# A change to a kernel

A Trainium2 kernel in raw Bass. Each change is traced through the code before it is run; then its result is given, and at the end why.

## The inputs

From the reference program:

~~~python
D_MODEL = 1024
BATCH = 1
SEQ = 256
DEPTH = 1
DEC_BATCH = 1
DEC_SEQ = 64
PAST_LEN = 512
CHUNK = 64
N_META = 16
N_HEADS = 8
N_KV = 2
Q_PER_KV = N_HEADS // N_KV
HEAD_DIM = 64
D_ATTN = N_HEADS * HEAD_DIM
D_KV = N_KV * HEAD_DIM
WINDOW = 128
WIN_CHUNKS = WINDOW // CHUNK
ROPE_DIM = HEAD_DIM // 4
ROPE_THETA = 500000.0
D_RNN = D_MODEL
N_RNN_BLOCKS = 8
RNN_BLOCK = D_RNN // N_RNN_BLOCKS
CONV_W = 4
LRU_C = 8.0
N_GROUPS = 4
EXPERTS_PER_GROUP = 4
N_EXPERTS = N_GROUPS * EXPERTS_PER_GROUP
TOP_K_INNER = 2
D_EXPERT = 512
ALPHA = (2 * DEPTH) ** 0.25
BETA = (8 * DEPTH) ** -0.25
LN_EPS = 1e-5
D_IN = D_ATTN + 2 * D_KV + 2 * D_RNN + 2 * D_MODEL
IN_SPLITS = (D_ATTN, D_ATTN + D_KV, D_ATTN + 2 * D_KV, D_ATTN + 2 * D_KV + D_RNN, D_ATTN + 2 * D_KV + 2 * D_RNN)
kernel_name = 'hybrid_swa_sink_rglru_hmoe_stream_step'
~~~

The reference program's inputs, by name, type and shape:

~~~text
x_prompt: float32 [1, 256, 1024]
x_sample: float32 [1, 64, 1024]
cache_meta_k: float32 [1, 1, 16, 2, 64]
cache_meta_v: float32 [1, 1, 16, 2, 64]
cache_win_k: float32 [1, 1, 128, 2, 64]
cache_win_v: float32 [1, 1, 128, 2, 64]
state_conv: float32 [1, 1, 3, 1024]
state_h: float32 [1, 1, 1024]
meta_tokens: float32 [16, 1024]
ln_in_g: float32 [1024]
ln_in_b: float32 [1024]
w_in: float32 [1, 1024, 4864]
b_gate: float32 [1, 2048]
attn_sinks: float32 [1, 8]
conv_w: float32 [1, 4, 1024]
conv_b: float32 [1, 1024]
w_rg_a: float32 [1, 8, 128, 128]
b_rg_a: float32 [1, 1024]
w_rg_x: float32 [1, 8, 128, 128]
b_rg_x: float32 [1, 1024]
lru_lambda: float32 [1, 1024]
w_branch_attn: float32 [1, 512, 1024]
w_branch_rnn: float32 [1, 1024, 1024]
w_out: float32 [1, 1024, 1024]
ln1_g: float32 [1, 1024]
ln1_b: float32 [1, 1024]
w_group: float32 [1, 1024, 4]
b_group: float32 [1, 4]
w_router: float32 [1, 1024, 4, 4]
b_router: float32 [1, 4, 4]
w_gate: float32 [1, 16, 1024, 512]
w_up: float32 [1, 16, 1024, 512]
w_down: float32 [1, 16, 512, 1024]
ln2_g: float32 [1, 1024]
ln2_b: float32 [1, 1024]
~~~

## The kernel

This version passes the check below. Parts that the changes do not touch are left out, as marked.

~~~python
from contextlib import ExitStack
import numpy as np
# ... lines 3 to 8 stand in the diff
AX_X = mybir.AxisListType.X
P = 128
D = 1024
KD = D // P
SEQ, DEC, META = 256, 64, 16
NTOK = SEQ + DEC
NALL = NTOK + META
CHUNK, WIN = 64, 128
NH, NKV, HD = 8, 2, 64
# ... lines 18 to 24 left out
QKV = (NH + 2 * NKV) * HD
# ... lines 26 to 29 left out
FE = 512
KF = FE // P
TILE_ROWS = (128, 128, DEC + META)
# ... lines 33 to 37 left out
FIRST, REST = 64, 32
CAP = FIRST + REST
LEVELS = NTOK // CAP
NOV = 2 * NTOK // (CAP + 1)
NITEM = NE + NOV
# ... lines 43 to 51 stand in the diff
def const_layout():
    cols, at = {}, 0
    for name, n in (("ident", P), ("before", P), ("ones", P), ("cos", 3 * HALF), ("sin", 3 * HALF),
                    ("iota_cap", CAP), ("iota_item", NITEM), ("iota_ov", NOV), ("expert", NE),
                    ("level", LEVELS), ("tie", 4), ("token", 3), ("valid", 3), ("eps", 1)):
        cols[name] = (at, at + n)
# ... lines 58 to 95 left out
class Ring:
    def __init__(self, banks, full, free, names):
        self.banks, self.full, self.free = banks, full, free
        self.index = {n: i for i, n in enumerate(names)}
# ... lines 100 to 105 left out
    def claim(self, eng, name):
        _, free, n = self.sems(name)
        if n >= 1:
            eng.wait_ge(free, n)
        return self.bank(name)
    def arrived(self, eng, name):
        full, _, n = self.sems(name)
        eng.wait_ge(full, n + 1)
        return self.bank(name)
    def emptied(self, eng, name):
        _, free, n = self.sems(name)
        eng.wait_ge(free, n + 1)
    def f_full(self, name):
        return self.sems(name)[0]
    def f_free(self, name):
        return self.sems(name)[1]
class Steps:
    def __init__(self, eng, sem):
        self.eng, self.sem, self.n = eng, sem, 0
# ... lines 125 to 130 left out
def wait_past(eng, sem, n):
    if not (isinstance(n, int) and n == 0):
        eng.wait_ge(sem, n)
CHUNKS = 5
def chunk_keys(c):
    lo = max(0, (c - 2) * CHUNK)
    hi = (c + 1) * CHUNK
    return lo, hi, lo % P
def chunk_blocks(c):
    if c == 4:
        return [(0, P), (P, DEC + META)]
    lo, hi, off = chunk_keys(c)
    out, at, end = [], 0, off + hi - lo
    while at < end:
        out.append((at, min(P, end - at)))
        at += P
    return out + [(end, META)]
def pe_fills():
# ... lines 149 to 155 stand in the diff
    for c in range(KD):
        m += [("r", c), ("i", c)]
    gr = iter(range(KD))
    for c in range(CHUNKS + 1):
        if c < CHUNKS:
            s += [("S", c, g) for g in range(4)]
        if c >= 1:
            m += [("PT", c - 1, b) for b in range(len(chunk_blocks(c - 1)))]
        for _ in range(GR_AFTER[c]):
# ... lines 165 to 172 stand in the diff
    s += ["logits", "ranks", "index"]
    return m, s
OUT_ORDER = (("out", 0), ("out", 1), ("z1T", 0), ("out", 2), ("z1T", 1), ("z1T", 2))
GR_AFTER = [3, 1, 1, 1, 1, 1]
GELU_AT = [c for c in range(CHUNKS) if sum(GR_AFTER[:c]) < 4 <= sum(GR_AFTER[:c + 1])]
def build(nc, t, outs):
    (y_prompt, y_sample, meta_k, meta_v, win_k, win_v, conv_p, h_p, new_k, new_v, conv_s, h_s) = outs
    with ExitStack() as ctx:
        def sb(name, shape, dt=F32):
            return ctx.enter_context(nc.sbuf_tensor(name, shape, dt))
# ... lines 183 to 188 stand in the diff
        const = sb("const", [P, NCONST])
        small = sb("small", [P, 900])
        index_i = sb("index_i", [P, NITEM], I32)
        slot_i = sb("slot_i", [P, 2, 3], I32)
        ctrl_i = sb("ctrl_i", [P, NWORD], I32)
        class Area:
            def __init__(self, tensor, base, end):
                self.t, self.at, self.end = tensor, base, end
            def take(self, *dims):
                n = int(np.prod(dims))
                ap = self.t[:, self.at:self.at + n]
                self.at += n
                assert self.at <= self.end, (self.at, self.end)
                if len(dims) == 2:
                    ap = ap.rearrange("p (a b) -> p a b", b=dims[1])
                if len(dims) == 3:
                    ap = ap.rearrange("p (a b c) -> p a b c", b=dims[1], c=dims[2])
                return ap
# ... lines 207 to 218 stand in the diff
        xpad = scr.take(KD, XPAD)
        xc = scr.take(KD, TW)
        dec = scr.take(KD, TW)
        inp = scr.take(KD, TW)
        gate_i = scr.take(KD, TW)
# ... lines 224 to 232 stand in the diff
        w_down = [slots[:, i * EXP + 2 * KD * FE:(i + 1) * EXP].rearrange("p (k f) -> p k f", f=D)
# ... lines 234 to 240 stand in the diff
        z1T = rnnT
        ea = Area(work, 3 * D, NWORK)
        xg = [ea.take(D) for _ in range(3)]
# ... lines 244 to 248 left out
        mtmp = [[gb[:, i, NTOK * w:NTOK * w + NTOK] for w in range(2)] for i in range(2)]
# ... lines 250 to 261 left out
        hbg = sm.take(2 * KD)
# ... lines 263 to 288 left out
        M = Ring(banks[0:4], [sem(f"m_full{i}") for i in range(4)], [sem(f"m_free{i}") for i in range(4)], names_m)
        S = Ring(banks[4:8], [sem(f"s_full{i}") for i in range(4)], [sem(f"s_free{i}") for i in range(4)], names_s)
        TB, HB, TH, YB, BB = banks[0:2], banks[2:5], banks[5], banks[6], banks[7]
        z1_dram = nc.dram_tensor("z1_rows", [NTOK, D], F32, kind="Internal")
        y_dram = nc.dram_tensor("expert_rows", [NITEM * CAP, D], F32, kind="Internal")
# ... lines 294 to 297 left out
        vec_in = sem("vec_in")
        sink_in = sem("sink_in")
# ... lines 300 to 306 stand in the diff
        rows_ready = sem("rows_ready")
        scaled = sem("scaled")
# ... lines 309 to 314 stand in the diff
        exp_made = sem("exp_made")
        prob_ready = sem("prob_ready")
        gelu_sq, gelu_cube, gelu_tanh, gelu_done = [sem(f"gelu_{n}") for n in ("sq", "cube", "tanh", "done")]
        rnn_made = sem("rnn_made")
        tail_staged = sem("tail_staged")
        merge_made = sem("merge_made")
# ... lines 321 to 330 left out
        g_in = [sem(f"gate_in{i}") for i in range(3)]
        u_in = [sem(f"up_in{i}") for i in range(3)]
        d_in = [sem(f"down_in{i}") for i in range(3)]
# ... lines 334 to 352 left out
        def unit_consumed(eng, u):
            if u < U_XR:
                M.arrived(eng, ("qkv", 2, u))
            elif u < U_RG:
                M.arrived(eng, ("xr", 2 * (u - U_XR) + 1))
            elif u == U_RG:
                M.arrived(eng, ("i", KD - 1))
            elif u < U_MERGE:
                M.arrived(eng, ("gr", 2 * (u - U_GR) + 1))
            elif u < U_OUT:
# ... lines 363 to 373 stand in the diff
            w_in = t["w_in"][0].rearrange("(k p) n -> p k n", p=P)
            w_pa, w_pr, w_o = t["w_branch_attn"][0], t["w_branch_rnn"][0], t["w_out"][0]
            xp, xs = t["x_prompt"][0], t["x_sample"][0]
            sp.dma_start(rows[:, 0, :], xp[0:P, :]).then_inc(x_in[0], 16)
            sp.dma_start(const[:], t["const"]).then_inc(const_in, 16)
            sp.dma_start(rows[:, 1, :], xp[P:2 * P, :]).then_inc(x_in[1], 16)
# ... lines 380 to 388 stand in the diff
                    sp.dma_start(half[:, 0], t["w_rg_a"][0].rearrange("n c e -> c n e")).then_inc(done, 16)
                    sp.dma_start(half[:, 1], t["w_rg_x"][0].rearrange("n c e -> c n e")).then_inc(done, 16)
                elif u < U_MERGE:
                    col = 256 * u if u < U_RG else C_GR + 256 * (u - U_GR)
                    sp.dma_start(wide, w_in[:, :, col:col + 256]).then_inc(done, 16)
                elif u < U_OUT:
                    mp, kind = divmod(u - U_MERGE, 4)
                    cols = slice(256 * mp, 256 * mp + 256)
                    if kind < 2:
                        col = C_GL + D * kind + 256 * mp
                        sp.dma_start(wide, w_in[:, :, col:col + 256]).then_inc(done, 16)
                    elif kind == 2:
                        for g in range(NKV):
                            src = w_pa[256 * g:256 * g + 256, cols].rearrange("(c d) n -> d c n", d=HD)
                            sp.dma_start(wide[HD * g:HD * g + HD, 0:4], src).then_inc(done, 16)
                    else:
                        sp.dma_start(wide, w_pr[:, cols].rearrange("(k p) n -> p k n", p=P)).then_inc(done, 16)
                else:
                    c = 256 * (u - U_OUT)
                    sp.dma_start(wide, w_o[:, c:c + 256].rearrange("(k p) n -> p k n", p=P)).then_inc(done, 16)
            def load_hidden(e, s):
                src = (t["w_gate"][0, e:e + 1], t["w_up"][0, e:e + 1]) if isinstance(e, int) else \
                    (t["w_gate"][0, bass.ds(e, 1)], t["w_up"][0, bass.ds(e, 1)])
                sp.dma_start(w_gate[s], src[0].rearrange("o (k p) f -> p (o k) f", p=P)).then_inc(g_in[s], 16)
                sp.dma_start(w_up[s], src[1].rearrange("o (k p) f -> p (o k) f", p=P)).then_inc(u_in[s], 16)
            def load_down(e, s):
                src = t["w_down"][0, e:e + 1] if isinstance(e, int) else t["w_down"][0, bass.ds(e, 1)]
                sp.dma_start(w_down[s], src.rearrange("o (k p) f -> p (o k) f", p=P)).then_inc(d_in[s], 16)
# ... lines 417 to 435 stand in the diff
                for s in range(3):
                    i = 3 * n + s
                    sp.wait_ge(hta_full, i - 2)
                    load_hidden(i, s)
                    sp.wait_ge(ya_full, i - 2)
                    load_down(i, s)
            sp.wait_ge(hta_full, NE - 3)
            load_hidden(NE - 1, 0)
            sp.wait_ge(ya_full, NE - 3)
            load_down(NE - 1, 0)
            sp.wait_ge(ctrl_done, 1)
            count = sp.value_load(ctrl_i[0:1, W_COUNT:W_COUNT + 1], min_val=0, max_val=NOV)
            with sp.If(count > 0):
                with sp.Fori(0, count) as v:
                    sp.wait_ge(ya_full, v + NE)
# ... lines 451 to 459 left out
        def _(pool):
            for name, key, spec in (("conv_w", "conv_w", "j (c p) -> (j c) p"), ("state_conv", "state_conv", "j (c p) -> (j c) p")):
                a, b = VEC[name]
                src = t[key][0] if name == "conv_w" else t[key][0, 0]
# ... lines 464 to 470 left out
            for h in range(2):
                src = t["attn_sinks"][0].rearrange("(c h) -> h c", h=2)[h:h + 1, :].to_broadcast([HD, 4])
# ... lines 473 to 541 left out
        def _(pe):
            pe.wait_ge(const_in, 16)
            def transpose_rows(kind, j, n):
                for h in range(2):
                    b = S.claim(pe, (kind, j, h))
                    for k in range(4):
# ... lines 548 to 553 stand in the diff
                transpose_rows("zT", j, n)
            for j in range(3):
# ... lines 556 to 573 stand in the diff
                b = M.claim(pe, name)
                o = (c % 2) * P
                n = rhs(0).shape[-1]
                for k in range(kk):
# ... lines 578 to 584 stand in the diff
                b = M.claim(pe, ("QT", j))
                for c in range(4):
                    mm = nc.tensor.transpose(b[:, c * P:c * P + n], qkv[0:n, j, c * P:c * P + P], ident[0:n, 0:n])
                mm.then_inc(M.f_full(("QT", j)), 1)
            b = M.claim(pe, "KT")
            for j in range(3):
                n = TILE_ROWS[j]
                mm = nc.tensor.transpose(b[:, P * j:P * j + n], qkv[0:n, j, NH * HD:NH * HD + P], ident[0:n, 0:n])
            mm.then_inc(M.f_full("KT"), 1)
# ... lines 594 to 597 left out
            nc.tensor.transpose(b[:, P:P + DEC + META], kS[0:DEC + META, :], ident[0:DEC + META, 0:DEC + META])\
                .then_inc(M.f_full("KS"), 1)
# ... lines 600 to 607 left out
            def scores(c):
                for g in range(4):
# ... lines 610 to 613 left out
                    if c < 4:
                        lo, hi, _ = chunk_keys(c)
                        nc.tensor.matmul(b[:, 0:hi - lo], q, kT[hp, lo:hi], start=True, stop=True)
                        mm = nc.tensor.matmul(b[:, hi - lo:hi - lo + META], q, kT[hp, NTOK:NALL], start=True, stop=True)
                    else:
                        mm = nc.tensor.matmul(b[:, 0:WIN + DEC + META], q, kTs[hp, :], start=True, stop=True)
                    mm.then_inc(S.f_full(("S", c, g)), 1)
            def turn_probs(c):
                blocks = chunk_blocks(c)
                pe.wait_ge(prob_ready, c + 1)
                for i, (at, n) in enumerate(blocks):
                    b = M.claim(pe, ("PT", c, i))
                    for g in range(4):
                        mm = nc.tensor.transpose(b[0:n, g * P:g * P + P], prob[c % 2][:, g, at:at + n], ident)
                    mm.then_inc(M.f_full(("PT", c, i)), 1)
            def attend(c):
# ... lines 630 to 635 left out
                for kv in range(NKV):
                    for half in range(2):
                        g = 2 * kv + half
                        for i, (at, n) in enumerate(blocks):
# ... lines 640 to 645 left out
                            mm = nc.tensor.matmul(b[HD * kv:HD * kv + HD, half * P:half * P + P], v,
                                                  pT[0:n, i, g * P:g * P + P],
                                                  start=(i == 0), stop=(i == len(blocks) - 1))
                mm.then_inc(M.f_full(("PV", c)), 1)
            for name in (("QT", 0), ("QT", 1), ("QT", 2), "KT", "KS"):
                M.emptied(pe, name)
            gr = iter(range(KD))
            for c in range(CHUNKS + 1):
                if c < CHUNKS:
                    scores(c)
                if c >= 1:
# ... lines 657 to 675 stand in the diff
            pe.wait_ge(merge_made, KD)
            for kind, j in OUT_ORDER:
                n = OUT_ROWS[j]
                if kind == "z1T":
                    pe.wait_ge(rows_ready, 3 + j + 1)
                    transpose_rows("z1T", j, n)
                    continue
                for h in range(2):
                    b = S.claim(pe, ("out", j, h))
# ... lines 685 to 691 stand in the diff
                    mm.then_inc(S.f_full(("out", j, h)), 1)
            pe.wait_ge(router_in, 64)
            b = S.claim(pe, "logits")
            for j in range(3):
# ... lines 696 to 701 left out
                mm = nc.tensor.matmul(b[0:n, 20 * j:20 * j + 20], ones[0:1, 0:n], br[:, :], start=False, stop=True)
            mm.then_inc(S.f_full("logits"), 1)
# ... lines 704 to 709 left out
            for i in range(3):
                mm = nc.tensor.matmul(b[:, NE * 3:NE * 4], ones, e_sum[:, i, :], start=(i == 0), stop=(i == 2))
# ... lines 712 to 714 left out
            for k in range(2):
                for j in range(3):
                    mm = nc.tensor.matmul(b[0:CAP, 0:NITEM], rank_hot[:, k, CAP * j:CAP * j + CAP], item_hot[:, k, NITEM * j:NITEM * j + NITEM],
# ... lines 718 to 720 left out
            def turn(i, s, n):
                pe.wait_ge(xg_in[s], 16 * (n + 1))
                wait_past(pe, xt_made, i)
                for h in range(2):
                    for k in range(4):
                        mm = nc.tensor.transpose(TB[h][:, k * CAP:k * CAP + CAP], xg[s][0:CAP, P * (4 * h + k):P * (4 * h + k) + P],
                                                 ident[0:CAP, 0:CAP])
                mm.then_inc(xt_full, 1)
            def tiles(bank, cols, lhsT, rhs, kk, m):
                for k in range(kk):
                    for j in range(P // m):
                        mm = nc.tensor.matmul(bank[m * j:m * j + m, cols], lhsT(k), rhs(k, j), start=(k == 0), stop=(k == kk - 1))
# ... lines 733 to 795 left out
        def _(act):
            step = Steps(act, act_step)
            run = nc.scalar.activation
            def norm_rows_load(g, b):
                for i, name in enumerate((g, b)):
                    row = t[name] if len(t[name].shape) == 2 else t[name].rearrange("(o d) -> o d", o=1)
                    act.dma_start(gb[:, i, :], row.to_broadcast([P, D])).then_inc(norm_in, 16)
            def deviation(i, j, n):
                act.wait_ge(var_ready, 3 * i + j + 1)
                run(rstd[0:n, j:j + 1], mv[0:n, j, 1:2], ACT.Sqrt, bias=eps[0:n, :], scale=1.0).then_inc(std_ready, 1)
            norm_rows_load("ln_in_g", "ln_in_b")
# ... lines 807 to 823 stand in the diff
                        src = b[0:n, 0:256].rearrange("p (c d) -> p c d", d=HD)
                    else:
                        dst, src = qkv[0:n, j, NH * HD:QKV], b[0:n, 0:256]
                    nc.scalar.copy(dst, src).then_inc(M.f_free(("qkv", j, u)), 1)
            act.wait_ge(zeroed, 1)
            act.dma_start(y_dram[CAP * (NITEM - 1):CAP * NITEM, :], merged[0:CAP, 0:4, :].rearrange("p k n -> p (k n)")[:, 0:D])\
                .then_inc(yb_out, 16)
# ... lines 831 to 839 stand in the diff
                for x in range(n // CHUNK):
                    cp = nc.scalar.copy(qT[:, 2 * j + x, :].rearrange("p (c q) -> p c q", q=CHUNK), b[:, x])
                cp.then_inc(M.f_free(("QT", j)), 1)
            b = M.arrived(act, "KT")
            nc.scalar.copy(kT, b[:, 0:NALL]).then_inc(M.f_free("KT"), 1)
            b = M.arrived(act, "KS")
            nc.scalar.copy(kTs, b[:, 0:WIN + DEC + META]).then_inc(M.f_free("KS"), 1)
            act.wait_ge(cols_ready, 1)
            for c in range(KD):
# ... lines 849 to 851 left out
                run(dec[:, c, :], th_r[:, c % 2, :], ACT.Exp, bias=nsp4[:, c:c + 1], scale=nsp4[:, c:c + 1])\
                    .then_inc(M.f_free(("r", c)), 1)
                run(inp[:, c, :], th_r[:, c % 2, :], ACT.Tanh, bias=sp4[:, c:c + 1], scale=sp4[:, c:c + 1])
                b = M.arrived(act, ("i", c))
                run(gate_i[:, c, :], b[:, 0:TW], ACT.Tanh, bias=hbx[:, c:c + 1], scale=0.5)\
                    .then_inc(M.f_free(("i", c)), 1)
# ... lines 858 to 862 left out
            def exps(c):
# ... lines 864 to 866 left out
                for g in range(4):
                    b = S.arrived(act, ("S", c, g))
                    run(prob[c % 2][:, g, off:n], b[:, 0:n - off], ACT.Exp, bias=nm[:, c % 2, g:g + 1], scale=HD ** -0.5,
                        accum_out=rs[:, c % 2, g:g + 1]).then_inc(S.f_free(("S", c, g)), 1)
                run(es[:, c % 2, :], m_c[:, c % 2, :], ACT.Exp).then_inc(exp_made, 1)
            def gelu_inner(h):
                act.wait_ge(gelu_cube, h + 1)
                run(gel, gel, ACT.Tanh, scale=(2.0 / np.pi) ** 0.5).then_inc(gelu_tanh, 1)
            gr = iter(range(KD))
            for c in range(CHUNKS + 1):
                if c < CHUNKS:
                    exps(c)
                if c >= 1:
                    for i, (_, n) in enumerate(chunk_blocks(c - 1)):
                        b = M.arrived(act, ("PT", c - 1, i))
# ... lines 882 to 887 stand in the diff
                if c == GELU_AT[0] + 1:
                    gelu_inner(0)
                for _ in range(GR_AFTER[c]):
                    cc = next(gr)
                    b = M.arrived(act, ("gr", cc))
                    nc.scalar.copy(rnnT[:, cc, :], b[:, 0:NTOK]).then_inc(M.f_free(("gr", cc)), 1)
                    if cc % 4 == 3:
                        M.emptied(act, ("gr", cc))
# ... lines 896 to 911 stand in the diff
                act.wait_ge(rows_ready, 3 + j + 1)
                n = OUT_ROWS[j]
                act.dma_start(z1_dram[P * j:P * j + n, :], rows[0:n, j, :]).then_inc(z1_out, 16)
                for h in range(2):
                    b = S.arrived(act, ("z1T", j, h)).rearrange("p (k n) -> p k n", n=P)
                    nc.scalar.copy(z1T[:, 4 * h:4 * h + 4, P * j:P * j + n], b[:, :, 0:n])\
                        .then_inc(S.f_free(("z1T", j, h)), 1)
# ... lines 919 to 926 left out
            run(exo, exi, ACT.Exp).then_inc(lg_exp, 1)
# ... lines 928 to 930 left out
            def rows_out(i, s, n):
# ... lines 932 to 935 left out
                for h in range(2):
                    cols = slice(512 * h, 512 * h + 512)
                    dst = y_dram[i * CAP:i * CAP + FIRST, cols] if isinstance(i, int) else \
                        y_dram[bass.ds(i * CAP, FIRST), cols]
                    act.dma_start(dst, yo[s][FIRST * h:FIRST * h + FIRST, :]).then_inc(y_out[s], 16)
            def rest(i, b):
# ... lines 942 to 947 left out
                for j in range(4):
                    cols = slice(256 * j, 256 * j + 256)
                    dst = y_dram[i * CAP + FIRST:(i + 1) * CAP, cols] if isinstance(i, int) else \
# ... lines 951 to 987 left out
        def _(dve):
            step = Steps(dve, dve_step)
            V = nc.vector
            tt, stt, ts = V.tensor_tensor, V.scalar_tensor_tensor, V.tensor_scalar
# ... lines 992 to 999 left out
            def normed(i, j, n):
# ... lines 1001 to 1006 left out
                stt(rows[0:n, j, :], rows[0:n, j, :], rstd[0:n, j:j + 1], gb[0:n, 1, :], ALU.mult, ALU.add)\
                    .then_inc(rows_ready, 1)
            for j in range(4):
                if j < 3:
                    dve.wait_ge(x_in[j], 16 if j < 2 else 32)
# ... lines 1012 to 1017 stand in the diff
            alone(ts(sp_t[1], vc("lam", 0, KD), -1.0, None, ALU.mult))
            tt(sp_t[0], sp_t[1], vc("lam", 0, KD), ALU.max).then_inc(lam_ready, 1)
            step(ts(hba, vc("b_a", 0, KD), 0.5, None, ALU.mult))
            step(ts(hbx, vc("b_x", 0, KD), 0.5, None, ALU.mult))
            step(ts(hbg, vc("b_gate", 0, 2 * KD), 0.5, None, ALU.mult))
# ... lines 1023 to 1028 stand in the diff
                for u in range(3):
                    M.emptied(dve, ("qkv", j, u))
                heads = qkv[0:n, j, 0:(NH + NKV) * HD].rearrange("p (h d) -> p h d", d=HD)
# ... lines 1032 to 1039 left out
                tt(x2, rot[2][0:n], rot[3][0:n], ALU.add).then_inc(roped, 1)
# ... lines 1041 to 1047 left out
            for k in (15, 13, 11, 9, 7, 5, 3):
                alone(stt(sp_t[4], sp_t[4], 1.0 / k, sp_t[3], ALU.add, ALU.mult))
            alone(stt(sp_t[4], sp_t[4], 1.0, sp_t[2], ALU.add, ALU.mult))
            alone(ts(sp_t[5], vc("lam", 0, KD), -1.0, 0.0, ALU.mult, ALU.max))
            alone(stt(sp_t[5], sp_t[4], 2.0, sp_t[5], ALU.mult, ALU.add))
# ... lines 1053 to 1058 stand in the diff
                for j in range(1, CONVW):
                    for q in (c, c + 1):
                        dve.wait_ge(dve_step, step.n if j == CONVW - 1 and q > c else step.n - 1)
                        inst = stt(xc[:, q, :], xpad[:, q, j:j + TW], vc("conv_w", KD * j + q), xc[:, q, :], ALU.mult, ALU.add)
                        if j < CONVW - 1:
# ... lines 1064 to 1069 stand in the diff
                two = slice(c, c + 2)
                step(stt(gate_i[:, two, :], gate_i[:, two, :], 1.0, xc[:, two, :], ALU.add, ALU.mult))
                dve.wait_ge(asq_made, c // 2 + 1)
                stt(inp[:, two, :], asq[:, :, :], 1.0, inp[:, two, :], ALU.add, ALU.mult).then_inc(gate_prod, 1)
            def softmax_max(c):
# ... lines 1075 to 1085 left out
                tt(m_c[:, k, :], sink, m_c[:, k, :], ALU.subtract).then_inc(max_ready, 1)
# ... lines 1087 to 1108 left out
            def gelu_cubes(h):
                dve.wait_ge(gelu_sq, h + 1)
                M.emptied(dve, ("gr", 4 * h + 3))
                stt(gel, gel, 1.0, rnnT[:, 4 * h:4 * h + 4, :], ALU.add, ALU.mult).then_inc(gelu_cube, 1)
            def branch(h):
                four = slice(4 * h, 4 * h + 4)
                dve.wait_ge(gelu_tanh, h + 1)
                stt(rnnT[:, four, :], gel, 1.0, rnnT[:, four, :], ALU.add, ALU.mult).then_inc(gelu_done, 1)
# ... lines 1117 to 1119 left out
                stt(rnnT[:, four, SEQ:NTOK], gate_i[:, four, TP + GAP:TW], 0.5, rnnT[:, four, SEQ:NTOK], ALU.mult, ALU.mult)\
                    .then_inc(rnn_made, 1)
            dve.wait_ge(sink_in, 32)
            for c in range(CHUNKS + 1):
                if c < CHUNKS:
                    softmax_max(c)
                    softmax_norm(c)
                if c >= 1:
# ... lines 1128 to 1133 stand in the diff
                    gelu_cubes(0)
# ... lines 1135 to 1140 stand in the diff
            V.tensor_copy(stage[:, 48:56], gate_i[:, :, TP - 1])
# ... lines 1142 to 1156 stand in the diff
            for j in range(3):
                n = OUT_ROWS[j]
                for h in range(2):
                    half = rows[0:n, j, 512 * h:512 * h + 512]
                    b = S.arrived(dve, ("out", j, h))
                    stt(half, b[0:n, :], 0.5, half, ALU.mult, ALU.add).then_inc(S.f_free(("out", j, h)), 1)
# ... lines 1163 to 1315 left out
def kernel(**inputs):
# ... lines 1317 to 1323 left out
    for key, a in arrays.items():
        aps[key[3:]] = nc.dram_tensor(key, a.shape, F32, kind="ExternalInput").ap()
# ... lines 1326 to 1329 left out
~~~

## The check

Each version is built for the chip and then run in the instruction-level simulator with its race detector on. The run must end, and the outputs must be finite and agree with the reference within bounds. A version can fail by a data race, a semaphore race, a deadlock, NaN or inf, wrong values, a read of memory that it has not written, or a refusal by the build. The simulator fills memory that was never written with NaN and refuses most reads of bytes that still belong to an earlier tile. The race detector takes semaphore waits and drains, with what follows from them, as order. Queue order serves between TensorE's matmuls and transposes, except in the row-tile case below; on another engine it does not order a compute instruction's write after an earlier compute instruction's read, whatever the distance. It also counts as data races, when nothing orders them, two engines on one PSUM bank and 32-partition quadrant, reads included; two matmuls from different row tiles of one tiling mode into one bank and quadrant; and two Pool instructions in which different Q7 cores both read or both write the same 16 partitions, the cores being counted from each operand's start partition. A wait on an engine's compute instruction covers its earlier compute instructions. Most reads of SBUF or PSUM bytes last written under another tensor's name are refused, padding included.

## Change 1, to the kernel above

~~~diff
--- before.py
+++ after.py
@@ -3,6 +3,7 @@
 import concourse.bass as bass
 from concourse import mybir
 F32 = mybir.dt.float32
+F32R = mybir.dt.float32r
 I32 = mybir.dt.int32
 ALU = mybir.AluOpType
 ACT = mybir.ActivationFunctionType
@@ -43,9 +44,11 @@
 W_COUNT, W_REST, W_BEFORE, W_TOTAL = NOV, NOV + 1, NOV + 1 + NE, NOV + 1 + 2 * NE
 NWORD = W_TOTAL + 1
 UNIT = KD * 256
-RING = 6
+RING = 3
 U_QKV, U_XR, U_RG, U_GR, U_MERGE, U_OUT = 0, 3, 7, 8, 12, 28
 NUNIT = 32
+SPLIT = [*range(U_RG), *range(U_GR, U_MERGE)] + [u for u in range(U_MERGE, U_OUT) if (u - U_MERGE) % 4 < 2]
+SPLIT_AT = ((9, 1), (10, 2), (11, 4))
 C_XR = QKV
 C_GR = C_XR + D
 C_GL = C_GR + D
@@ -149,7 +152,7 @@
     m, s = [], []
     for j in range(3):
         s += [("zT", j, h) for h in range(2)]
-        m += [("qkv", j, u) for u in range(3)]
+    m += [("qkv", j, u) for u in range(3) for j in range(3)]
     s.append("vec")
     m += [("xr", c) for c in range(KD)]
     m += [("QT", j) for j in range(3)] + ["KT", "KS"]
@@ -165,8 +168,8 @@
             m.append(("gr", next(gr)))
         if c >= 1:
             m.append(("PV", c - 1))
-    for mm in range(KD):
-        m += [("ga", mm), ("gr_gate", mm), ("pa", mm), ("pr", mm)]
+    for p in range(0, KD, 2):
+        m += [(kind, mm) for kind in ("ga", "gr_gate", "pa", "pr") for mm in (p, p + 1)]
     s.append("tail")
     for kind, j in OUT_ORDER:
         s += [(kind, j, h) for h in range(2)]
@@ -183,6 +186,17 @@
         def sem(name):
             return ctx.enter_context(nc.semaphore(name))
         EXP = KD * FE + KD * FE + KF * D
+        HALF_Z = KD // 2 * (NALL + META)
+        with ExitStack() as under:
+            def lower(name, n, dt=F32R):
+                return under.enter_context(nc.sbuf_tensor(name, [P, n], dt))
+            lower("under_slots", 2 * EXP - HALF_Z, F32)
+            z_low_0 = lower("z_low_0", HALF_Z)
+            low_t = lower("weights_low", RING * UNIT)
+            high_t = lower("weights_high", 2 * UNIT)
+            z_low_1 = lower("z_low_1", HALF_Z)
+            lower("under_rest", EXP - (RING + 2) * UNIT - HALF_Z + 3 * D, F32)
+            z_high = lower("z_high", 2 * HALF_Z)
         slots = sb("expert_slots", [P, 3 * EXP])
         NWORK = 3 * D + KD * (NALL + META) + 2 * KD * NTOK + 4 * NTOK + 160
         work = sb("work", [P, NWORK])
@@ -207,12 +221,14 @@
         def cst(name):
             return const[:, CC[name][0]:CC[name][1]]
         ident, before, ones = cst("ident"), cst("before"), cst("ones")
-        scr = Area(slots, 0, 2 * EXP)
+        scr = Area(slots, 0, 2 * EXP - HALF_Z)
+        ring_end = 2 * EXP + (RING + 2) * UNIT + HALF_Z
+        scr2 = Area(slots, ring_end, 3 * EXP)
         qkv = scr.take(3, QKV)
         qT = scr.take(CHUNKS, 4 * CHUNK)
         kT = scr.take(NALL)
         kTs = scr.take(WIN + DEC + META)
-        vM, vS, vW = scr.take(P), scr.take(P), scr.take(P)
+        vW = scr.take(P)
         kW, kS = scr.take(P), scr.take(P)
         prob = [scr.take(4, 272), scr.take(4, 272)]
         pT = scr.take(3, 512)
@@ -224,9 +240,15 @@
         gel_at = scr.at
         th_r = scr.take(2, TW)
         asq = scr.take(2, TW)
-        rot_t = scr.take(4, 80)
         gel = slots[:, gel_at:gel_at + 4 * NTOK].rearrange("p (c n) -> p c n", n=NTOK)
-        ring = [slots[:, 2 * EXP + i * UNIT:2 * EXP + (i + 1) * UNIT] for i in range(RING)]
+        zl = [z[:, :].rearrange("p (k n) -> p k n", n=NALL + META) for z in (z_low_0, z_low_1)]
+        rot_t = scr2.take(4, 80)
+        vM, vS = scr2.take(P), scr2.take(P)
+        ring = [slots[:, 2 * EXP + i * UNIT:2 * EXP + (i + 1) * UNIT] for i in range(RING + 1)]
+        def at_ring(u):
+            return RING if u == NUNIT - 1 else u % RING
+        high = [high_t[:, i * UNIT:(i + 1) * UNIT] for i in range(2)]
+        low = [low_t[:, i * UNIT:(i + 1) * UNIT] for i in range(RING)]
         w_gate = [slots[:, i * EXP:i * EXP + KD * FE].rearrange("p (k f) -> p k f", f=FE) for i in range(3)]
         w_up = [slots[:, i * EXP + KD * FE:i * EXP + 2 * KD * FE].rearrange("p (k f) -> p k f", f=FE)
                 for i in range(3)]
@@ -234,7 +256,8 @@
                   for i in range(3)]
         area = Area(work, 0, NWORK)
         rows = area.take(3, D)
-        zT = area.take(KD, NALL + META)
+        area.take(2 * HALF_Z)
+        zh = z_high[:, :].rearrange("p (k n) -> p k n", n=NALL + META)
         rnnT = area.take(KD, NTOK)
         attnT = area.take(4, NTOK)
         merged = area.take(KD, NTOK)
@@ -300,7 +323,7 @@
         cache_in = sem("cache_in")
         vm_in = sem("vm_in")
         router_in = sem("router_in")
-        unit_in = [sem(f"unit_in{i}") for i in range(RING)]
+        unit_in = [sem(f"unit_in{i}") for i in range(RING + 1)]
         dve_step, act_step, pool_step = sem("dve_step"), sem("act_step"), sem("pool_step")
         var_ready = sem("var_ready")
         std_ready = sem("std_ready")
@@ -309,6 +332,7 @@
         roped = sem("roped")
         side_keys = sem("side_keys")
         conv_made = sem("conv_made")
+        high_made, low_made, zh_made = sem("high_made"), sem("low_made"), sem("zh_made")
         asq_made, gate_prod = sem("asq_made"), sem("gate_prod")
         sqrt_made = sem("sqrt_made")
         max_ready = sem("max_ready")
@@ -363,11 +387,23 @@
                 M.arrived(eng, (("ga", "gr_gate", "pa", "pr")[(u - U_MERGE) % 4], 2 * ((u - U_MERGE) // 4) + 1))
             else:
                 S.arrived(eng, ("out", 2, (u - U_OUT) // 2))
+        def split_order(u):
+            return SPLIT.index(u)
+        def high_of(eng, u):
+            n = split_order(u)
+            unit_loaded(eng, u)
+            if n >= 2:
+                unit_consumed(eng, SPLIT[n - 2])
+            nc.scalar.copy(high[n % 2], ring[u % RING]).then_inc(high_made, 1)
+        def low_of(eng, u):
+            eng.wait_ge(high_made, split_order(u) + 1)
+            nc.vector.tensor_tensor(low[u % RING], ring[u % RING], high[split_order(u) % 2], ALU.subtract)\
+                .then_inc(low_made, 1)
         def unit_loaded(eng, u):
             n = 0
-            for v in range(u % RING, u + 1, RING):
+            for v in [v for v in range(u + 1) if at_ring(v) == at_ring(u)]:
                 n += 32 if v == U_RG or (U_MERGE <= v < U_OUT and (v - U_MERGE) % 4 == 2) else 16
-            eng.wait_ge(unit_in[u % RING], n)
+            eng.wait_ge(unit_in[at_ring(u)], n)
         block = ctx.enter_context(nc.Block())
         @block.sync
         def _(sp):
@@ -380,9 +416,12 @@
             sp.dma_start(rows[0:DEC, 2, :], xs).then_inc(x_in[2], 16)
             sp.dma_start(rows[DEC:DEC + META, 2, :], t["meta_tokens"]).then_inc(x_in[2], 16)
             def unit(u):
-                if u >= RING:
+                if u == NUNIT - 1:
+                    unit_consumed(sp, SPLIT[-1])
+                    unit_consumed(sp, SPLIT[-2])
+                elif u >= RING:
                     unit_consumed(sp, u - RING)
-                dst, done = ring[u % RING], unit_in[u % RING]
+                dst, done = ring[at_ring(u)], unit_in[at_ring(u)]
                 wide = dst.rearrange("p (k n) -> p k n", n=256)
                 if u == U_RG:
                     half = dst.rearrange("p (w n e) -> p w n e", w=2, e=P)
@@ -417,19 +456,24 @@
             def expert(e, s):
                 load_hidden(e, s)
                 load_down(e, s)
-            for u in range(U_MERGE + 8):
+            def expert_part(e, part):
+                dst = (w_gate, w_up, w_down)[part][e]
+                src = (t["w_gate"], t["w_up"], t["w_down"])[part][0, e].rearrange("(k p) f -> p k f", p=P)
+                sp.dma_start(dst, src).then_inc((g_in, u_in, d_in)[part][e], 16)
+            for u in range(U_MERGE + RING):
                 unit(u)
             sp.wait_ge(rnn_made, 2)
             M.emptied(sp, ("PV", CHUNKS - 1))
             sp.wait_ge(tail_staged, 1)
             sp.wait_ge(kv_out, 16 * 6)
-            expert(0, 0)
-            for u in range(U_MERGE + 8, U_MERGE + 12):
+            for u in range(U_MERGE + RING, NUNIT):
+                part, odd = divmod(u - U_MERGE - RING, 2)
+                if not odd and part < 5:
+                    expert_part(*divmod(part, 3))
                 unit(u)
-            expert(1, 1)
-            for u in range(U_MERGE + 12, NUNIT):
-                unit(u)
-            for u in range(NUNIT - RING, NUNIT):
+                if u == U_OUT + 1:
+                    expert_part(1, 2)
+            for u in range(U_OUT, NUNIT):
                 unit_consumed(sp, u)
             expert(2, 2)
             with sp.Fori(1, NE // 3) as n:
@@ -548,6 +592,8 @@
                         kk = 4 * h + k
                         mm = nc.tensor.transpose(b[:, k * P:k * P + n], rows[0:n, j, kk * P:kk * P + P], ident[0:n, 0:n])
                     mm.then_inc(S.f_full((kind, j, h)), 1)
+            def parts(u):
+                return [w.rearrange("p (k n) -> p k n", n=256) for w in (high[split_order(u) % 2], low[u % RING])]
             for j in range(3):
                 n = TILE_ROWS[j]
                 pe.wait_ge(rows_ready, j + 1)
@@ -556,18 +602,32 @@
                 n = TILE_ROWS[j]
                 for h in range(2):
                     S.emptied(pe, ("zT", j, h))
-                for u in range(3):
-                    if j == 0:
-                        unit_loaded(pe, u)
-                    w = ring[u].rearrange("p (k n) -> p k n", n=256)
+            for u in range(3):
+                pe.wait_ge(low_made, split_order(u) + 1)
+                for j in range(3):
+                    n = TILE_ROWS[j]
+                    at = META + P * j
                     b = M.claim(pe, ("qkv", j, u))
+                    wh, wl = parts(u)
                     for k in range(KD):
-                        mm = nc.tensor.matmul(b[0:n, 0:256], zT[:, k, META + P * j:META + P * j + n], w[:, k, :],
-                                              start=(k == 0), stop=(k == KD - 1))
+                        z = slice(at, at + n)
+                        nc.tensor.matmul(b[0:n, 0:256], zh[:, k, z], wh[:, k, :], start=(k == 0), stop=False)
+                        nc.tensor.matmul(b[0:n, 0:256], zh[:, k, z], wl[:, k, :], start=False, stop=False)
+                        mm = nc.tensor.matmul(b[0:n, 0:256], zl[k // 4][:, k % 4, z], wh[:, k, :], start=False, stop=(k == KD - 1))
                     mm.then_inc(M.f_full(("qkv", j, u)), 1)
             pe.wait_ge(vec_in, 128)
             b = S.claim(pe, "vec")
             nc.tensor.transpose(b[:, 0:NVEC], vrow[0:NVEC, :], ident[0:NVEC, 0:NVEC]).then_inc(S.f_full("vec"), 1)
+            def chan_split(u, c, name, lo):
+                pe.wait_ge(low_made, split_order(u) + 1)
+                wh, wl = parts(u)
+                b = M.claim(pe, name)
+                o = slice((c % 2) * P, (c % 2) * P + P)
+                for k in range(KD):
+                    nc.tensor.matmul(b[:, 0:NALL - lo], wh[:, k, o], zh[:, k, lo:NALL], start=(k == 0), stop=False)
+                    nc.tensor.matmul(b[:, 0:NALL - lo], wh[:, k, o], zl[k // 4][:, k % 4, lo:NALL], start=False, stop=False)
+                    mm = nc.tensor.matmul(b[:, 0:NALL - lo], wl[:, k, o], zh[:, k, lo:NALL], start=False, stop=(k == KD - 1))
+                mm.then_inc(M.f_full(name), 1)
             def chan(u, c, name, rhs, kk):
                 unit_loaded(pe, u)
                 w = ring[u % RING].rearrange("p (k n) -> p k n", n=256)
@@ -578,7 +638,7 @@
                     mm = nc.tensor.matmul(b[:, 0:n], w[:, k, o:o + P], rhs(k), start=(k == 0), stop=(k == kk - 1))
                 mm.then_inc(M.f_full(name), 1)
             for c in range(KD):
-                chan(U_XR + c // 2, c, ("xr", c), lambda k: zT[:, k, 0:NALL], KD)
+                chan_split(U_XR + c // 2, c, ("xr", c), 0)
             pe.wait_ge(roped, 3)
             for j in range(3):
                 n = OUT_ROWS[j]
@@ -657,19 +717,23 @@
                     turn_probs(c - 1)
                 for _ in range(GR_AFTER[c]):
                     cc = next(gr)
-                    chan(U_GR + cc // 2, cc, ("gr", cc), lambda k: zT[:, k, META:NALL], KD)
+                    chan_split(U_GR + cc // 2, cc, ("gr", cc), META)
                 if c >= 1:
                     attend(c - 1)
-            for m in range(KD):
-                u = U_MERGE + 4 * (m // 2)
-                fills = ((0, "ga", lambda k: zT[:, k, META:NALL], KD), (1, "gr_gate", lambda k: zT[:, k, META:NALL], KD),
-                         (2, "pa", lambda k: attnT[:, k, :], 4), (3, "pr", lambda k: rnnT[:, k, :], KD))
-                for o, name, rhs, kk in fills:
-                    if m == 0 and o == 2:
-                        M.emptied(pe, ("PV", CHUNKS - 1))
-                    if m == 0 and o == 3:
-                        pe.wait_ge(rnn_made, 2)
-                    chan(u + o, m, (name, m), rhs, kk)
+            for p in range(0, KD, 2):
+                u = U_MERGE + 2 * p
+                for m in (p, p + 1):
+                    chan_split(u, m, ("ga", m), META)
+                for m in (p, p + 1):
+                    chan_split(u + 1, m, ("gr_gate", m), META)
+                if p == 0:
+                    M.emptied(pe, ("PV", CHUNKS - 1))
+                for m in (p, p + 1):
+                    chan(u + 2, m, ("pa", m), lambda k: attnT[:, k, :], 4)
+                if p == 0:
+                    pe.wait_ge(rnn_made, 2)
+                for m in (p, p + 1):
+                    chan(u + 3, m, ("pr", m), lambda k: rnnT[:, k, :], KD)
             pe.wait_ge(tail_staged, 1)
             b = S.claim(pe, "tail")
             nc.tensor.transpose(b[0:64, 0:P], stage, ident).then_inc(S.f_full("tail"), 1)
@@ -685,7 +749,7 @@
                     for q in range(2):
                         u = U_OUT + 2 * h + q
                         unit_loaded(pe, u)
-                        w = ring[u % RING].rearrange("p (k n) -> p k n", n=256)
+                        w = ring[at_ring(u)].rearrange("p (k n) -> p k n", n=256)
                         for k in range(KD):
                             mm = nc.tensor.matmul(b[0:n, 256 * q:256 * q + 256], merged[:, k, P * j:P * j + n], w[:, k, :],
                                                   start=(k == 0), stop=(k == KD - 1))
@@ -807,17 +871,22 @@
             act.wait_ge(const_in, 16)
             for j in range(3):
                 deviation(0, j, TILE_ROWS[j])
+            high_of(act, SPLIT[0])
             for j in range(3):
                 n = TILE_ROWS[j]
                 for h in range(2):
                     b = S.arrived(act, ("zT", j, h)).rearrange("p (k n) -> p k n", n=P)
                     if j == 2:
-                        nc.scalar.copy(zT[:, 4 * h:4 * h + 4, 0:META], b[:, :, DEC:DEC + META])
+                        nc.scalar.copy(zh[:, 4 * h:4 * h + 4, 0:META], b[:, :, DEC:DEC + META])
                     at = META + P * j
-                    nc.scalar.copy(zT[:, 4 * h:4 * h + 4, at:at + n], b[:, :, 0:n]).then_inc(S.f_free(("zT", j, h)), 1)
-            for j in range(3):
-                n = TILE_ROWS[j]
-                for u in range(3):
+                    nc.scalar.copy(zh[:, 4 * h:4 * h + 4, at:at + n], b[:, :, 0:n]).then_inc(zh_made, 1)
+                if j == 0:
+                    high_of(act, SPLIT[1])
+            for u in range(3):
+                if u > 0:
+                    high_of(act, SPLIT[u + 1])
+                for j in range(3):
+                    n = TILE_ROWS[j]
                     b = M.arrived(act, ("qkv", j, u))
                     if u < NKV:
                         dst = qkv[0:n, j, 0:NH * HD].rearrange("p (c g d) -> p g c d", g=NKV, d=HD)[:, u]
@@ -831,9 +900,12 @@
             act.wait_ge(lam_ready, 1)
             run(sp_t[1], sp_t[0], ACT.Exp, scale=-1.0).then_inc(lam_exp, 1)
             for c in range(KD):
+                if c % 2 == 0:
+                    high_of(act, SPLIT[c // 2 + 4])
                 b = M.arrived(act, ("xr", c))
                 nc.scalar.copy(xpad[:, c, GAP:GAP + TP], b[:, 0:TP])
                 nc.scalar.copy(xpad[:, c, TP + 2 * GAP:XPAD], b[:, TP:NALL]).then_inc(M.f_free(("xr", c)), 1)
+            high_of(act, SPLIT[8])
             for j in range(3):
                 n = OUT_ROWS[j]
                 b = M.arrived(act, ("QT", j)).rearrange("p (c x q) -> p x c q", c=4, q=CHUNK)
@@ -882,6 +954,9 @@
                         if i == 0 and c >= 2:
                             M.arrived(act, ("PV", c - 2))
                         nc.scalar.copy(pT[0:n, i, :], b[0:n, :]).then_inc(M.f_free(("PT", c - 1, i)), 1)
+                for n, at in SPLIT_AT:
+                    if c == at:
+                        high_of(act, SPLIT[n])
                 if c == 0:
                     act.wait_ge(gate_prod, 4)
                     run(inp[:, :, :], inp[:, :, :], ACT.Sqrt, scale=0.25).then_inc(sqrt_made, 1)
@@ -896,16 +971,19 @@
                         if cc > 3:
                             act.wait_ge(gelu_done, 1)
                         run(gel, rnnT[:, cc - 3:cc + 1, :], ACT.Square, scale=0.044715 ** 0.5).then_inc(gelu_sq, 1)
+            high_of(act, SPLIT[12])
             gelu_inner(1)
-            for m in range(KD):
-                if m == 0:
-                    act.wait_ge(rows_ready, 3)
-                if m >= 2:
-                    act.wait_ge(merge_made, m - 1)
+            act.wait_ge(rows_ready, 3)
+            for p in range(0, KD, 2):
                 for w, name in enumerate(("ga", "gr_gate")):
-                    b = M.arrived(act, (name, m))
-                    run(mtmp[m % 2][w], b[:, 0:NTOK], ACT.Tanh, bias=hbg[:, KD * w + m:KD * w + m + 1], scale=0.5)\
-                        .then_inc(M.f_free((name, m)), 1)
+                    for m in (p, p + 1):
+                        if m >= 2:
+                            act.wait_ge(merge_made, m - 1)
+                        b = M.arrived(act, (name, m))
+                        run(mtmp[m % 2][w], b[:, 0:NTOK], ACT.Tanh, bias=hbg[:, KD * w + m:KD * w + m + 1], scale=0.5)\
+                            .then_inc(M.f_free((name, m)), 1)
+                    if p < KD - 2:
+                        high_of(act, SPLIT[13 + p + w])
             act.wait_ge(merge_made, KD)
             norm_rows_load("ln1_g", "ln1_b")
             def turned(j):
@@ -1012,6 +1090,22 @@
                     moments(j, TILE_ROWS[j])
                 if j > 0:
                     normed(0, j - 1, TILE_ROWS[j - 1])
+            low_of(dve, SPLIT[0])
+            for j in range(3):
+                n = TILE_ROWS[j]
+                for h in range(2):
+                    dve.wait_ge(zh_made, 2 * j + h + 1)
+                    four = slice(4 * h, 4 * h + 4)
+                    b = S.arrived(dve, ("zT", j, h)).rearrange("p (k n) -> p k n", n=P)
+                    if j == 2:
+                        tt(zl[h][:, :, 0:META], b[:, :, DEC:DEC + META], zh[:, four, 0:META], ALU.subtract)
+                    at = META + P * j
+                    tt(zl[h][:, :, at:at + n], b[:, :, 0:n], zh[:, four, at:at + n], ALU.subtract)\
+                        .then_inc(S.f_free(("zT", j, h)), 1)
+                if j == 0:
+                    low_of(dve, SPLIT[1])
+            low_of(dve, SPLIT[2])
+            low_of(dve, SPLIT[3])
             b = S.arrived(dve, "vec")
             V.tensor_copy(vcol, b[:, 0:NVEC]).then_inc(S.f_free("vec"), 1)
             S.emptied(dve, "vec")
@@ -1023,6 +1117,7 @@
             step(V.memset(xpad[:, :, 0:GAP], 0.0))
             states = vc("state_conv", 0, GAP * KD).rearrange("p (j c) -> p c j", c=KD)
             step(V.tensor_copy(xpad[:, :, TP + GAP:TP + 2 * GAP], states))
+            low_of(dve, SPLIT[4])
             rot = [rot_t[:, i, :].rearrange("p (h d) -> p h d", d=HALF) for i in range(4)]
             for j in range(3):
                 n = TILE_ROWS[j]
@@ -1053,6 +1148,7 @@
             alone(ts(sp4, sp_t[5], 0.5 * LRU_C, None, ALU.mult))
             ts(nsp4, sp_t[5], -0.5 * LRU_C, None, ALU.mult).then_inc(cols_ready, 1)
             for c in range(0, KD, 2):
+                low_of(dve, SPLIT[c // 2 + 5]) if c < 6 else None
                 for q in (c, c + 1):
                     M.emptied(dve, ("xr", q))
                     step(ts(xc[:, q, :], xpad[:, q, 0:TW], vc("conv_w", q), vc("conv_b", q), ALU.mult, ALU.add))
@@ -1064,6 +1160,7 @@
                             step(inst)
                         else:
                             inst.then_inc(conv_made, 1)
+            low_of(dve, SPLIT[8])
             for c in range(0, KD, 2):
                 for q in (c, c + 1):
                     M.emptied(dve, ("i", q))
@@ -1128,6 +1225,9 @@
                     b = M.arrived(dve, ("PV", c - 1))
                     V.tensor_copy(attnT[:, :, CHUNK * (c - 1):CHUNK * c], b[:, 0:256].rearrange("p (h q) -> p h q", q=CHUNK))\
                         .then_inc(M.f_free(("PV", c - 1)), 1)
+                for n, at in SPLIT_AT:
+                    if c == at:
+                        low_of(dve, SPLIT[n])
                 if c < 4:
                     recurrence(2 * c)
                 if c == GELU_AT[0] + 1:
@@ -1135,6 +1235,7 @@
                 if c == GELU_AT[0] + 2:
                     branch(0)
             gelu_cubes(1)
+            low_of(dve, SPLIT[12])
             branch(1)
             for k, at in ((0, TP), (1, XPAD - GAP)):
                 V.tensor_copy(stage[:, 24 * k:24 * k + 24].rearrange("p (j c) -> p c j", c=KD), xpad[:, :, at:at + GAP])
@@ -1142,15 +1243,19 @@
             V.tensor_copy(stage[:, 56:64], gate_i[:, :, TW - 1]).then_inc(tail_staged, 1)
             dve.wait_ge(zero_out, 16 * (NITEM - 1))
             dve.wait_ge(yb_out, 16)
-            for m in range(KD):
+            for p in range(0, KD, 2):
                 for w, (gate, proj) in enumerate((("ga", "pa"), ("gr_gate", "pr"))):
-                    M.emptied(dve, (gate, m))
-                    b = M.arrived(dve, (proj, m))
-                    stt(mtmp[m % 2][w], mtmp[m % 2][w], 1.0, b[:, 0:NTOK], ALU.add, ALU.mult)\
-                        .then_inc(M.f_free((proj, m)), 1)
-                for proj in ("pa", "pr"):
-                    M.emptied(dve, (proj, m))
-                tt(merged[:, m, :], mtmp[m % 2][0], mtmp[m % 2][1], ALU.add).then_inc(merge_made, 1)
+                    if p < KD - 2:
+                        low_of(dve, SPLIT[13 + p + w])
+                    for m in (p, p + 1):
+                        M.emptied(dve, (gate, m))
+                        b = M.arrived(dve, (proj, m))
+                        stt(mtmp[m % 2][w], mtmp[m % 2][w], 1.0, b[:, 0:NTOK], ALU.add, ALU.mult)\
+                            .then_inc(M.f_free((proj, m)), 1)
+                for m in (p, p + 1):
+                    for proj in ("pa", "pr"):
+                        M.emptied(dve, (proj, m))
+                    tt(merged[:, m, :], mtmp[m % 2][0], mtmp[m % 2][1], ALU.add).then_inc(merge_made, 1)
             b = S.arrived(dve, "tail")
             V.tensor_copy(stage_rows[0:64, :], b[0:64, 0:P]).then_inc(S.f_free("tail"), 1)
             dve.wait_ge(scaled, 3)
~~~

### Trace

**Step 1. The diff in order.**
- F32R is added. RING goes from 6 to 3. SPLIT lists 19 units (u0-6, 8-11, 12, 13, 16, 17, 20, 21, 24, 25).
- `pe_fills`: qkv fills go u-outer; merge fills go in pairs of channels.
- Temporary tensors z_low_0, weights_low, weights_high, z_low_1 and z_high lie below slots/work.
- `scr` shrinks; `scr2` holds rot_t, vM and vS. The ring gets a fourth slot for u31.
- New semaphores high_made, low_made and zh_made; unit_in has 4.
- SP: experts 0 and 1 load in parts.
- PE: qkv, xr, gr, ga and gr_gate become three F32R matmuls.
- ACT: `high_of` calls and zh copies. DVE: `low_of` calls and zl subtractions. Merge loops go in pairs.

**Step 2. Addresses.** EXP = 4096+4096+4096 = 12288, UNIT = 2048, HALF_Z = 4*352 = 1408. z_low_0 is at 23168..24576, low_t at 24576..30720, high_t at 30720..34816, z_low_1 at 34816..36224. `under_rest` is 12288-10240-1408+3072 = 3712, ending at 3*EXP+3D, so z_high begins at work offset 3072, which `area.take(2 * HALF_Z)` reserves. All sizes in bytes (92672, 5632, 24576, 16384, 14848) divide by 128, so padding adds nothing.

**Step 3. Does `scr` fit in 23168?** TP = 272, TW = 339 and XPAD = 342 follow from slices such as `TP + GAP:TW` being 64 wide. Sum: 2304+1280+336+208+128+256+2176+1536 = 8224; +2736 = 10960; +4*2712 = 21808; +678+678 = 23164. Four floats remain. `gel` ends at 23088. scr2 has 640 and takes 320+256 = 576. The assert holds and z_low_0 stays clear of asq.

**Step 4. low[i] and ring[i] are the same bytes.** Is a read refused under another name? `low_of` reads ring (DMA wrote it as slots) and writes low in the same instruction, element for element. PE then reads low_t only. ACT's read of ring precedes it through `eng.wait_ge(high_made, split_order(u) + 1)`. The next DMA writes slots again after `unit_consumed`. Non-split units are read as ring: u14 (pa) writes 4 blocks of 64+64 partitions and PE reads kk=4; none of the old low bytes is read.

**Step 5. Reuse of high[n % 2].** `high_of` waits `unit_consumed(eng, SPLIT[n - 2])`. Its PE fill came after low_made, so DVE's read of that high half is also covered. For n=2 it is ("qkv",2,0), the last fill of u0 in the new order. u31 goes to ring[3] = high[0], after SPLIT[-1]=25 and SPLIT[-2]=24 are consumed; closed.

**Step 6. Start-up.** ACT makes high 0, copies the j=0 banks with `.then_inc(zh_made, 1)`, then makes high 1. DVE waits `2*j+h+1` before reading the same PSUM bank, so the two readers do not collide, which the Trainium skill's PSUM page names an error even for two reads. f_free now comes from DVE after ACT finished. For j=2, columns 0:16 and 272:352 are written in zh and zl, so reads of 0:336 and 272:352 find data. The subtraction has one PSUM input; legal.

**Step 7. qkv and xr: deadlock?** ACT at u=1 makes high 2 (needs qkv(2,0)), at u=2 high 3 (needs u3 loaded, so u0 consumed, and qkv(2,1)). PE needs low_made 3 at u=2; DVE's low 2 comes before anything on vec. lam_ready is incremented before DVE blocks in low 4, and ACT reaches high 4 after it. In xr, high 5 at c=2 needs xr1, high 6 at c=4 needs xr3, high 7 (u8, slot 2) at c=6 needs xr5 and u5 consumed, high 8 (u9) needs xr7. DVE's low 5, 6, 7 sit at c=0, 2, 4, each waiting for ACT only, which copies without DVE. PE xr6/7 needs low_made 7. It advances.

**Step 8. Attention loop.** gr0..2 run at c=0, gr3 at c=1, gr4 at c=2, gr5 at c=3, gr6 at c=4, gr7 at c=5. high 9 (u10) at c=1 needs gr1 and the slot of u7, consumed at ("i",7). high 10 (u11) at c=2 needs gr3. high 11 (u12) at c=4 needs gr5 and u9 consumed. gr4 waits low_made 10, made at c=1; gr6 waits 11, made at c=2. DVE's wait for PV(3) before low 11 does not hold gr6. high 12 (u13) needs gr7, already copied. DVE's low 12 precedes branch(1), which waits on an ACT tanh issued after high 12. No cycle.

**Step 9. Merge, p=0.** PE fills ga0, ga1, gr_gate0, gr_gate1 in four banks. ACT drains ga0/1, then high 13 (u16, slot 1) needs gr_gate1 full and u16 loaded. SP first passes rnn_made 2, tail_staged and kv_out, none waiting on merging, then u15 (ga1) and u16. DVE sits in low 13. Next ACT drains gr_gate0/1; high 14 (u17, slot 2) needs pa1, for which PE has u14 and ga's banks. pr0 takes gr_gate0's bank and u15. DVE then merges 0 and 1.

**Step 10. Middle and last trips.** At p=2, ga2 needs low_made 14 and pa0's bank. ACT waits merge_made 1, then 2 before writing the two mtmp halves. u18 needs pr1, u19 ga3, u20 gr_gate3, whose bank DVE has freed. The same rotation holds at p=4, ending at SPLIT[18]; at p=6 no split is called. DVE's reads of mtmp follow `M.emptied(dve, (gate, m))`, and the sum follows both projections' emptied waits.

**Step 11. Expert loads over live bytes?** Parts 0..4 (u=15..23) cover 0..20480, scratch finished by rnn_made, PV(4), tail_staged and kv_out. down of expert 1 covers 20480..24576, z_low_0 included. It is issued after unit(29), whose wait is u26 = ("pa",7), after PE's last z_low read in gr_gate 7. expert(2,2) waits units 28..31, i.e. the last out fills; vM, vS, rot_t, low, high and z_low_1 are past use by then. u28, u29, u30 lie in slots 1, 2, 0 and u31 in slot 3, so all four output weights are resident.

**Step 12. Semaphores.** high_made and zh_made come from ACT only, low_made from DVE only. Each unit_in slot gets its next increment after the preceding load was waited for. `unit_loaded` sums by at_ring, 32 for u7 and pa units. u31 waits 16 on unit_in[3].

**Step 13. Values and rules.** hi*hi + hi*lo + lo*hi drops lo*lo only. Widths 256, 320 and 336 fit one bank. F32R operands come from ACT and DVE writes of that dtype, and both matmul operands match. The Trainium skill does not say how many bits float32r keeps. Lines 600-607, reading u7, are left out.

**Step 14. Weighing.** No fault follows. The riskiest access is the in-place low write over ring, closed by the high_made wait; next is u31 over high[0], closed by its two `unit_consumed` waits. Remaining doubt lies in builder rules for F32R and in unseen lines. The forecast is that it passes.

Verdict before the run: it passes the check (chance of passing: 87 in 100).

### Result

The version passed the check.

## Why change 1 passed

A near version deadlocked:

~~~text
DeadlockException: Deadlock detected!
simulate(): machine quiescent with 7 timeline(s) still parked — deadlock:
  Core 0: DVE waits for ACT, ACT waits for DVE.
  The program has branches, so an instruction said to be still to come may never run.
  Core 0: DVE is stuck at I-4990 (TensorTensor, kernel.py:398): high_made (Sem142) is 12 and must be >= 13. ACT I-3863 (TensorCopy, kernel.py:395) would add 1, but comes 2 instructions after I-3860, where ACT is stuck; 6 more instructions would add to it.
[cut]
~~~

From that version to this one (the hunks that bear on the fault; 4 others are left out):

~~~diff
--- before.py
+++ after.py
@@ -245,5 +245,7 @@
         rot_t = scr2.take(4, 80)
         vM, vS = scr2.take(P), scr2.take(P)
-        ring = [slots[:, 2 * EXP + i * UNIT:2 * EXP + (i + 1) * UNIT] for i in range(RING)]
+        ring = [slots[:, 2 * EXP + i * UNIT:2 * EXP + (i + 1) * UNIT] for i in range(RING + 1)]
+        def at_ring(u):
+            return RING if u == NUNIT - 1 else u % RING
         high = [high_t[:, i * UNIT:(i + 1) * UNIT] for i in range(2)]
         low = [low_t[:, i * UNIT:(i + 1) * UNIT] for i in range(RING)]
@@ -415,7 +417,10 @@
             sp.dma_start(rows[DEC:DEC + META, 2, :], t["meta_tokens"]).then_inc(x_in[2], 16)
             def unit(u):
-                if u >= RING:
+                if u == NUNIT - 1:
+                    unit_consumed(sp, SPLIT[-1])
+                    unit_consumed(sp, SPLIT[-2])
+                elif u >= RING:
                     unit_consumed(sp, u - RING)
-                dst, done = ring[u % RING], unit_in[u % RING]
+                dst, done = ring[at_ring(u)], unit_in[at_ring(u)]
                 wide = dst.rearrange("p (k n) -> p k n", n=256)
                 if u == U_RG:
@@ -967,6 +972,6 @@
                             act.wait_ge(gelu_done, 1)
                         run(gel, rnnT[:, cc - 3:cc + 1, :], ACT.Square, scale=0.044715 ** 0.5).then_inc(gelu_sq, 1)
+            high_of(act, SPLIT[12])
             gelu_inner(1)
-            high_of(act, SPLIT[12])
             act.wait_ge(rows_ready, 3)
             for p in range(0, KD, 2):
@@ -1230,6 +1235,6 @@
                 if c == GELU_AT[0] + 2:
                     branch(0)
+            gelu_cubes(1)
             low_of(dve, SPLIT[12])
-            gelu_cubes(1)
             branch(1)
             for k, at in ((0, TP), (1, XPAD - GAP)):
~~~

The closest place is the end of the attention loop, where the second gelu half crosses the split of u13. In ACT's stream `high_of(act, SPLIT[12])` stands before `gelu_inner(1)`; in DVE's, `gelu_cubes(1)` stands before `low_of(dve, SPLIT[12])`. `high_of` needs only the load of u13 and ("gr", 7), neither of which waits for these DVE steps.

The near version had both pairs reversed. DVE stood in `low_of`, where `split_order(u) + 1` is 13, with high_made at 12, as the message prints. ACT stood earlier, likely in `gelu_inner(1)` at `act.wait_ge(gelu_cube, h + 1)`, whose increment lay behind DVE's stuck instruction. The rule comes from code and message: of two in-order streams, at least one must issue what the other needs before its own wait. By the code, either swap alone breaks this cycle (not run).

A second cycle in the near version is not shown by its run: u31 shared a slot with u28 and waited for ("out", 2, 0), while PE needs u31 for ("out", 0, 1). Here `return RING if u == NUNIT - 1 else u % RING` gives u31 its own slot, and `unit_consumed(sp, SPLIT[-1])` guards the high half under it.

The trace in hindsight. The forecast was right. Step 8 decided it, putting high 12 before the tanh and noting that it needs only gr7; it did not mention that `gelu_cubes(1)` precedes low 12, though ACT's order alone suffices. Step 11 closed the second cycle with all four output weights resident. Step 3 inferred TP, TW and XPAD from slices, and steps 9 and 10 assume bank rotation from the left-out `Ring` lines. The pass settles, for build and simulator, the doubts of steps 13 and 14 about F32R rules, accuracy within the bounds, and unseen lines. It does not settle them for the chip.

To carry over. When a split step handed from ACT to DVE is inserted beside another handshake between the same two streams, write both orders side by side and check that the two streams do not both wait before issuing what the other needs. When a weight ring shrinks, count the units that one fill order needs resident together.
